# A change to a kernel

A Trainium2 kernel in raw Bass for eight cores. Each change is traced through the code before it is run; then its result is given, and at the end why.

## The inputs

From the reference program:

~~~python
D_MODEL = 1024
BATCH = 1
SEQ = 1024
DEPTH = 1
CONV_CH = D_MODEL
CONV_WIDTH = 31
HEAD_DIM = 128
HEADS_PER_GROUP = 4
ATTN_GROUPS = ((128, 1), (512, 4), (2048, 16))
N_GROUPS = len(ATTN_GROUPS)
N_ATTN_HEADS = HEADS_PER_GROUP * N_GROUPS
ATTN_WIDTH = N_ATTN_HEADS * HEAD_DIM
ATTN_OUT_WIDTH = HEADS_PER_GROUP * HEAD_DIM
BLOCK = 128
D_FF = 2816
EPS = 1e-6
IN_WIDTH = 2 * CONV_CH + 3 * ATTN_WIDTH + 2 * D_MODEL
kernel_name = "hybrid_conformer_dilated_attn_block"
_drawn_inputs = setup_inputs
def setup_inputs(seed: int = 0) -> dict:
    key = jax.random.key(seed)
    ks = jax.random.split(key, 24)
    def w(k, shape, fan_in):
        return jax.random.normal(k, shape, jnp.float32) * (fan_in ** -0.5)
    def gain(k, shape):
        return 1.0 + 0.02 * jax.random.normal(k, shape, jnp.float32)
    def small(k, shape):
        return 0.02 * jax.random.normal(k, shape, jnp.float32)
    Lr = DEPTH
    return {
        "x": jax.random.normal(ks[0], (BATCH, SEQ, D_MODEL), jnp.float32),
        "ffn1_norm": gain(ks[1], (Lr, D_MODEL)),
        "ffn1_w_gate": w(ks[2], (Lr, D_MODEL, D_FF), D_MODEL),
        "ffn1_w_up": w(ks[3], (Lr, D_MODEL, D_FF), D_MODEL),
        "ffn1_w_down": w(ks[4], (Lr, D_FF, D_MODEL), D_FF),
        "mix_norm": gain(ks[5], (Lr, D_MODEL)),
        "w_in": w(ks[6], (Lr, D_MODEL, IN_WIDTH), D_MODEL),
        "conv_dw_kernel": w(ks[7], (Lr, CONV_WIDTH, CONV_CH), CONV_WIDTH),
        "conv_dw_bias": small(ks[8], (Lr, CONV_CH)),
        "conv_ln_gain": gain(ks[9], (Lr, CONV_CH)),
        "conv_ln_bias": small(ks[10], (Lr, CONV_CH)),
        "conv_w_out": w(ks[11], (Lr, CONV_CH, D_MODEL), CONV_CH),
        "attn_w_out": w(ks[12], (Lr, ATTN_OUT_WIDTH, D_MODEL), ATTN_OUT_WIDTH),
        "w_o": w(ks[13], (Lr, D_MODEL, D_MODEL), D_MODEL),
        "ffn2_norm": gain(ks[14], (Lr, D_MODEL)),
        "ffn2_w_gate": w(ks[15], (Lr, D_MODEL, D_FF), D_MODEL),
        "ffn2_w_up": w(ks[16], (Lr, D_MODEL, D_FF), D_MODEL),
        "ffn2_w_down": w(ks[17], (Lr, D_FF, D_MODEL), D_FF),
        "final_norm": gain(ks[18], (D_MODEL,)),
    }
def setup_inputs(seed=0):
    import zlib
    import numpy as np
    out = dict(_drawn_inputs(seed))
    spreads = {}
    factors = {'ffn1_norm': 6.014,
     'mix_norm': 6.257,
     'conv_dw_bias': 34.26,
     'conv_ln_gain': 172.755,
     'conv_ln_bias': 177.68,
     'ffn2_norm': 28.902,
     'final_norm': 24.284}
    for name, (base, spread) in spreads.items():
        noise = np.random.default_rng([zlib.crc32(name.encode()), seed]).standard_normal(out[name].shape)
        drawn = base * np.exp(spread * noise) if base else spread * noise
        out[name] = __import__('jax').numpy.asarray(drawn.astype(out[name].dtype))
    for name, factor in factors.items():
        out[name] = (out[name] * factor).astype(out[name].dtype)
    return out
~~~

## The kernel

This version passes the check below. Parts that the changes do not touch are left out, as marked.

~~~python
from contextlib import ExitStack
import numpy as np
import concourse.bass as bass
from concourse import mybir
F32 = mybir.dt.float32
F32R = mybir.dt.float32r
ALU = mybir.AluOpType
ACT = mybir.ActivationFunctionType
AXX = mybir.AxisListType.X
CORES = 8
P = 128
SEQ = 1024
D_MODEL = 1024
KT = D_MODEL // P
D_FF = 2816
FT = D_FF // P
TAPS = 31
CONV_STEPS = KT * TAPS
SLOTS = 4
GROUPS = 3
DILATION = (1, 4, 16)
SCALE = float(P) ** -0.5
EPS = 1e-6
MASKED = 1e30
WINDOW = 2 * P
OWN = 3 * P
TOKENS = 704
PART = TOKENS // 2
NEAR = 320
NEAR_EACH = 192
CONV_FROM = 48
CONV_EACH = NEAR_EACH - CONV_FROM
SPAN = ((NEAR, TOKENS), (P, 4 * P), (0, 4 * P))
BLOCKS = tuple((hi - lo) // P for lo, hi in SPAN)
KEYS = sum(hi - lo for lo, hi in SPAN)
KEY_AT = (0, 384, 768, KEYS)
TOKEN_BLOCKS = (0, P, 2 * P, 3 * P, NEAR, NEAR + P, NEAR + 2 * P)
FIRST_BLOCK = (4, 1, 0)
OWN_BLOCK = 3
CHUNKS = (4, 2, 4, 4, 4, 4)
PLAIN = CHUNKS[0]
FIRST_TILE = tuple(sum(CHUNKS[:c]) for c in range(len(CHUNKS)))
GRANULE = 512
RING = 10
STAGE = 7
G_TILE, G_DOWN, LOADS = [], [], []
D_TILE, D_DOWN = [], []
_g = 0
for _c, _n in enumerate(CHUNKS):
    for _i in range(_n):
        G_TILE.append(_g)
        D_TILE.append(len(LOADS))
        _w = STAGE if _c else 4
        LOADS.append((_g, _w))
        _g += _w
    G_DOWN.append(_g)
    D_DOWN.append(len(LOADS))
    for _ in range(2):
        LOADS.append((_g, 4))
        _g += 4
G_END = _g
N_LOADS = len(LOADS)
LANDED = []
for _d, (_, _w) in enumerate(LOADS):
    _n = 32 if _w == STAGE else 16
    LANDED.append(_n + (LANDED[_d - 2] if _d >= 2 else 0))
F_OPS = []
for _d, (_g, _w) in enumerate(LOADS):
    _down = [_c for _c in range(len(CHUNKS)) if _d - D_DOWN[_c] in (0, 1)]
    _wide = CHUNKS[_down[0]] * P if _down else GRANULE
    _at = 0 if _w == STAGE else 3
    _first = 0
    while _first < _w:
        _n = min(2, _w - _first, RING - (_g + _first) % RING)
        if _first % 2:
            _n = 1
        F_OPS.append((_d, _at + _first, _g + _first, _n, _wide))
        _first += _n
FF2 = (512,) * 5 + (256,)
WO_ORDER = ((0, 0), (1, 0), (0, 1), (1, 1), (2, 0), (2, 1), (3, 0), (3, 1))
WO_LAST = tuple(WO_ORDER.index((j, 1)) for j in range(4))
_next = 0
def _take(n):
    global _next
    _next += n
    return _next - n
S_V, S_K = [()] * GROUPS, [0] * GROUPS
S_V[2] = (_take(1), _take(1), _take(1))
S_U = _take(2 * KT)
S_V[2] += (_take(1),)
S_Q = [_take(4) for _ in range(GROUPS)]
for _g in (2, 1, 0):
    S_K[_g] = _take(4)
for _g in (1, 0):
    S_V[_g] = tuple(_take(1) for _ in range(4))
S_GATES = _take(2 * KT)
S_ATTN = _take(SLOTS)
S_CONV = _take(KT)
S_WO = _take(KT)
S_UP2, S_DOWN2 = [], []
for _n in range(len(FF2) + 1):
    if _n < len(FF2):
        S_UP2.append(_take(KT if FF2[_n] == 512 else KT // 2))
    if _n >= 1:
        S_DOWN2.append(_take(FF2[_n - 1] // P))
N_SLABS = _next
N_DMAS = N_SLABS // 2
SLAB = 1024
N_RAW = 3
N_W = RING // 2
EXTRA_FROM = ((S_V[0][3] + N_W) // 2 + N_RAW, (S_CONV + N_W) // 2 + N_RAW + 2, (S_WO + N_W) // 2 + N_RAW + 3)
EXTRA_SLOTS = ((3, 4), (5,), (6, 7, 8))
SLOT, LAST_IN_SLOT, LOAD_NUMBER = [], [], []
_free = list(range(N_RAW))
for _d in range(N_DMAS):
    for _at, _slots in zip(EXTRA_FROM, EXTRA_SLOTS):
        if _d == _at:
            _free = list(_slots) + _free
    _slot = _free.pop(0)
    _free.append(_slot)
    _before = [_e for _e in range(_d) if SLOT[_e] == _slot]
    SLOT.append(_slot)
    LAST_IN_SLOT.append(_before[-1] if _before else None)
    LOAD_NUMBER.append(len(_before) + 1)
N_SLOTS = N_RAW + sum(len(_slots) for _slots in EXTRA_SLOTS)
X_BEFORE = (0, 4, 6, 7)
V_NORM1, V_MIX, V_NORM2, V_LNG, V_LNB, V_DWB = range(0, 48, 8)
V_TAPS = 48
N_VEC = V_TAPS + KT * TAPS
C_IDENT, C_MEAN = 0, P
N_CONST = 2 * P
N_SLOPES = SLOTS * GROUPS
BANK_USES, B_TILE, B_DOWN = [], [], []
for _c, _n in enumerate(CHUNKS):
    for _i in range(FIRST_TILE[_c], FIRST_TILE[_c] + _n):
        B_TILE.append(len(BANK_USES))
        if _i < PLAIN:
            BANK_USES += [("gate", _i)] * 2 + [("up", _i)] * 2
            if _i == 0:
                BANK_USES += [("mean", 0)] * 2
        else:
            BANK_USES += [(_what, _i - PLAIN) for _what in ("P6", "P1", "P7", "P5", "P4")]
    B_DOWN.append(len(BANK_USES))
    for _j in range(KT):
        BANK_USES += [("down", KT * _c + _j)] * 2
BANK_FROM = len(BANK_USES) % 8
N_DOWN1 = KT * len(CHUNKS)
FORM_T1, FORM_T3, FORM_T2, FORM_B21, FORM_T4, FORM_B11, FORM_B22 = range(7)
UNITS = [("q", 1), ("q", 2), ("q_t", 1), ("q", 3), ("q_t", 2), ("q_t", 3)] + [("k", _n + 1) for _n in range(SLOTS * GROUPS)]
Q_UNIT, Q_T_UNIT, K_UNIT = (0, 1, 3), (2, 4, 5), 6
def build_block(nc, x_in, w_slabs, vecs, consts, slopes_in, dists, final_gain, out):
    with ExitStack() as ctx:
        def alloc(name, shape, dt=F32, scope=ctx):
            return scope.enter_context(nc.sbuf_tensor(name, shape, dt))
        def sem(name):
            return ctx.enter_context(nc.semaphore(name))
        raw = alloc("raw", [P, 2 * STAGE, GRANULE])
        w_hi = alloc("w_hi", [P, RING, GRANULE], F32R)
        w_lo = alloc("w_lo", [P, RING, GRANULE], F32R)
        vec = alloc("vec", [P, N_VEC])
        const = alloc("const", [P, N_CONST])
        ident = const[:, C_IDENT:C_IDENT + P]
        mean_ones = const[:, C_MEAN:C_MEAN + P]
        slopes = alloc("slopes", [P, N_SLOPES])
        eps = alloc("eps", [P, 1])
        scores_odd = alloc("scores_odd", [P, KEYS])
        rstd = scores_odd[:, 0:TOKENS]
        tok_rstd = alloc("tok_rstd", [P, len(TOKEN_BLOCKS)])
        neg_max = alloc("neg_max", [P, SLOTS])
        denom = alloc("denom", [P, SLOTS])
        row_sq = alloc("row_sq", [P, 2, 2])
        row_rstd = alloc("row_rstd", [P, 2])
        with ExitStack() as model:
            h_hi = alloc("h_hi", [P, KT, TOKENS], F32R, model)
            h_lo = alloc("h_lo", [P, KT, TOKENS], F32R, model)
            t_hi = alloc("t_hi", [P, 3, 4, PART], F32R, model)
            t_lo = alloc("t_lo", [P, 3, 4, PART], F32R, model)
        with ExitStack() as attention:
            p_t = alloc("p_t", [P, KEYS], F32, attention)
            gates = alloc("gates", [P, 2, D_MODEL], F32, attention)
            a_hi = alloc("a_hi", [P, SLOTS, P], F32R, attention)
            a_lo = alloc("a_lo", [P, SLOTS, P], F32R, attention)
            n_hi = alloc("n_hi", [P, KT, P], F32R, attention)
            n_lo = alloc("n_lo", [P, KT, P], F32R, attention)
            late_raw = alloc("late_raw", [P, 2, 2 * SLAB], F32, attention)
            alloc("attention_rest", [P, 2 * KT * TOKENS - KEYS - 2 * D_MODEL - 2 * SLOTS * P - 2 * KT * P - 4 * SLAB], F32,
                  attention)
            v_tok = [alloc(f"v_tok{g}", [P, BLOCKS[g], SLOTS * P], F32, attention) for g in range(GROUPS)]
            x_own = alloc("x_own", [P, D_MODEL], F32, attention)
            dist = alloc("dist", [P, KEYS], F32, attention)
            y = alloc("y", [P, KT, P], F32, attention)
        with ExitStack() as second:
            last_raw = alloc("last_raw", [P, 3, 2 * SLAB], F32, second)
            alloc("attention_place", [P, 2 * KT * TOKENS - 6 * SLAB], F32, second)
            f2_hi = alloc("f2_hi", [P, FT, P], F32R, second)
            f2_lo = alloc("f2_lo", [P, FT, P], F32R, second)
            alloc("x_own_place", [P, sum(BLOCKS) * SLOTS * P + D_MODEL - 2 * FT * P], F32, second)
            later_raw = alloc("later_raw", [P, 2 * SLAB], F32, second)
        alloc("h_place", [P, 2 * KT * TOKENS + 24 * PART])
        with ExitStack() as ffn1:
            x_t = alloc("x_t", [P, KT, TOKENS], F32, ffn1)
            f_hi = alloc("f_hi", [P, max(CHUNKS), TOKENS], F32R, ffn1)
            f_lo = alloc("f_lo", [P, max(CHUNKS), TOKENS], F32R, ffn1)
            squares2 = alloc("squares2", [P, 2, TOKENS], F32, ffn1)
            gbuf, hid = squares2[:, 0], squares2[:, 1]
            acc = alloc("acc", [P, TOKENS], F32, ffn1)
            half_sum = acc[:, :].rearrange("p (h t) -> p h t", h=2)
        with ExitStack() as mixer:
            with ExitStack() as convolution:
                z = alloc("z", [P, KT, 2, CONV_EACH], F32, convolution)
            with ExitStack() as squares:
                y_square = alloc("y_square", [P, KT, P], F32, squares)
            alloc("z_place", [P, KT, 2, CONV_EACH], F32, mixer)
            with ExitStack() as gating:
                u_gate = alloc("u_gate", [P, 2, 2 * CONV_EACH], F32, gating)
                u_val = alloc("u_val", [P, 2, 2 * CONV_EACH], F32, gating)
            with ExitStack() as queries:
                q_tok = alloc("q_tok", [P, 2, SLOTS * P], F32, queries)
            scores_even = alloc("scores_even", [P, KEYS], F32, mixer)
            s_buf = (scores_even, scores_odd)
            ln_rstd = alloc("ln_rstd", [P, P], F32, mixer)
            k_t = [alloc(f"k_t{g}", [P, SLOTS, BLOCKS[g] * P], F32, mixer) for g in range(GROUPS)]
            q_t = [alloc(f"q_t{g}", [P, SLOTS, P], F32, mixer) for g in range(GROUPS)]
            own_hi = alloc("own_hi", [P, KT, P], F32R, mixer)
            own_lo = alloc("own_lo", [P, KT, P], F32R, mixer)
        with ExitStack() as last:
            mix_a = alloc("mix_a", [P, D_MODEL], F32, last)
            mix = alloc("mix", [P, D_MODEL], F32, last)
            m_hi = alloc("m_hi", [P, KT, P], F32R, last)
            m_lo = alloc("m_lo", [P, KT, P], F32R, last)
            x2 = alloc("x2", [P, D_MODEL], F32, last)
            h2_hi = alloc("h2_hi", [P, KT, P], F32R, last)
            h2_lo = alloc("h2_lo", [P, KT, P], F32R, last)
            g2 = alloc("g2", [P, 2, 512], F32, last)
            f2 = alloc("f2", [P, 2, 512], F32, last)
            gain_row = alloc("gain_row", [P, D_MODEL], F32, last)
            sq_row = alloc("sq_row", [P, 512], F32, last)
        ps = ctx.enter_context(nc.psum_tensor("ps", [P, 8, 512], F32))
        def pair(b):
            return ps[:, b % 8:b % 8 + 2, 0:PART]
        def part_bank(b):
            return ps[:, b % 8, 0:PART]
        def bank(n):
            return ps[:, (n + BANK_FROM) % 8, :]
        def parts(ap):
            return ap.rearrange("p (h t) -> p h t", h=2)
        def conv_columns(ap):
            return ap[:, NEAR:TOKENS].rearrange("p (s j) -> p s j", s=2)[:, :, CONV_FROM:NEAR_EACH]
        def two(ap):
            return ap.rearrange("p (s j) -> p s j", s=2)
        def quarter(b):
            return bank(b)[:, 0:2 * P]
        SET_A, SET_B = (7, 0, 1), (2, 3, 4)
        SCORE_BANKS = (SET_A, SET_A, SET_B, SET_A)
        WEIGHT_BANKS = (SET_A, SET_B, SET_A, SET_B)
        LN_BANK = 4
        U_BANK = ((4, 5), (6, 7))
        VALUE_BANKS = ((4, 5, 6), (6, 2, 3), (0, 1, 2, 3))
        GATE_BANKS, YA_BANKS = (5, 6), (0, 1)
        YC_BANK, TURN_BANK, WO_BANK = (5, 6, 7, 2), (3, 4, 3, 4), (0, 1, 5, 6)
        HIDDEN_BANKS, DOWN_BANKS = ((7, 2), (0, 1)), (5, 6)
        slab_loaded = [sem(f"slab_loaded{i}") for i in range(N_SLOTS)]
        first_landed = sem("first_landed")
        load_landed = [sem(f"load_landed{i}") for i in range(2)]
        granule_rounded, granule_split, granule_used = sem("granule_rounded"), sem("granule_split"), sem("granule_used")
        sums_made, product_ready = sem("sums_made"), sem("product_ready")
        p1_kept, u2_made, u3_made, c22_made, t5_made, c21_made, first_gate, w_made = (
            sem("p1_kept"), sem("u2_made"), sem("u3_made"), sem("c22_made"), sem("t5_made"), sem("c21_made"), sem("first_gate"),
            sem("w_made"))
        first_act, second_act = sem("first_act"), sem("second_act")
        normed, t1_made, t3_made, t2_made, t4_made = (
            sem("normed"), sem("t1_made"), sem("t3_made"), sem("t2_made"), sem("t4_made"))
        form_rounded, form_ready = sem("form_rounded"), sem("form_ready")
        slab_rounded, slab_split, slab_used = sem("slab_rounded"), sem("slab_split"), sem("slab_used")
        vec_loaded, const_loaded, slopes_loaded = sem("vec_loaded"), sem("const_loaded"), sem("slopes_loaded")
        dist_loaded, gain_loaded = sem("dist_loaded"), sem("gain_loaded")
        eps_made, table_loaded = sem("eps_made"), sem("table_loaded")
        x_loaded = [sem(f"x_loaded{d}") for d in range(KT)]
        prep_rounded, prep_ready = sem("prep_rounded"), sem("prep_ready")
        squared, square_added = sem("squared"), sem("square_added")
        mean_ready, rooted, rstd_ready = sem("mean_ready"), sem("rooted"), sem("rstd_ready")
        gate_ready, gate_scaled, gate_act, gate_weighted = (
            sem("gate_ready"), sem("gate_scaled"), sem("gate_act"), sem("gate_weighted"))
        up_ready, hid_made, f_rounded, f_ready = sem("up_ready"), sem("hid_made"), sem("f_rounded"), sem("f_ready")
        down_ready, down_added = sem("down_ready"), sem("down_added")
        x_turned, x_own_made = sem("x_turned"), sem("x_own_made")
        u_ready, u_scaled, u_gated, z_made = sem("u_ready"), sem("u_scaled"), sem("u_gated"), sem("z_made")
        conv_step = sem("conv_step")
        v_ready, v_made, k_ready, k_made = sem("v_ready"), sem("v_made"), sem("k_ready"), sem("k_made")
        own_made = sem("own_made")
        q_ready, q_made, q_turned, q_t_made = sem("q_ready"), sem("q_made"), sem("q_turned"), sem("q_t_made")
        y_mean_ready, y_centred, y_squared = sem("y_mean_ready"), sem("y_centred"), sem("y_squared")
        y_var_ready, y_rooted, y_inverted, y_scaled = (
            sem("y_var_ready"), sem("y_rooted"), sem("y_inverted"), sem("y_scaled"))
        y_biased, y_act, n_rounded, n_ready = sem("y_biased"), sem("y_act"), sem("n_rounded"), sem("n_ready")
        gates_ready, gates_kept, gates_act = sem("gates_ready"), sem("gates_kept"), sem("gates_act")
        scores_ready, biased, max_made, max_negated = (
            sem("scores_ready"), sem("biased"), sem("max_made"), sem("max_negated"))
        exp_made, denom_inverted, p_ready = sem("exp_made"), sem("denom_inverted"), sem("p_ready")
        p_turned, p_t_made = sem("p_turned"), sem("p_t_made")
        o_ready, a_rounded, a_ready = sem("o_ready"), sem("a_rounded"), sem("a_ready")
        yc_ready, yc_gated, ya_ready, ya_gated, mixed = (
            sem("yc_ready"), sem("yc_gated"), sem("ya_ready"), sem("ya_gated"), sem("mixed"))
        m_turned, m_rounded, m_ready = sem("m_turned"), sem("m_rounded"), sem("m_ready")
        wo_ready, x2_made, x2_turned, h2_rounded, h2_ready = (
            sem("wo_ready"), sem("x2_made"), sem("x2_turned"), sem("h2_rounded"), sem("h2_ready"))
        row_squared, row_summed, row_rooted, row_inverted = (
            sem("row_squared"), sem("row_summed"), sem("row_rooted"), sem("row_inverted"))
# ... lines 309 to 315 left out
        def flat(ap):
            return ap.rearrange("p a b -> p (a b)")
# ... lines 318 to 326 left out
        def raw_slab(s):
            return raw_slot(s // 2)[:, s % 2 * SLAB:(s % 2 + 1) * SLAB]
        def ring_slab(w, s):
            at = (G_END + 2 * s) % RING
            return flat(w[:, at:at + 2, :])
        def staged(d, first, n, wide=GRANULE):
            at = STAGE * (d % 2) + first
            return raw[:, at:at + n, 0:wide]
        def ringed(w, g, n, wide=GRANULE):
            return w[:, g % RING:g % RING + n, 0:wide]
        def spare(d):
            return flat(staged(d, 0, 3))[:, 0:4 * PART].rearrange("p (k t) -> p k t", k=4)
        first_part, second_part = slice(0, PART), slice(PART, TOKENS)
        def form(n, hi, t):
            if n in (FORM_T1, FORM_T2, FORM_T3):
                at = {FORM_T1: 0, FORM_T2: 1, FORM_T3: 2}[n]
                return t[:, at]
            k, part = {FORM_B11: (0, first_part), FORM_T4: (0, second_part), FORM_B21: (4, first_part),
                       FORM_B22: (4, second_part)}[n]
            return hi[:, k:k + 4, part]
        def form_hi(n):
            return form(n, h_hi, t_hi)
        def form_lo(n):
            return form(n, h_lo, t_lo)
        row_temp = squares2[:, :, :].rearrange("p a (h t) -> p (a h) t", h=2)
        def form_temp(n):
            if n == FORM_B11:
                return row_temp
            return spare({FORM_T1: 0, FORM_T3: 1, FORM_T2: 0, FORM_B21: 1, FORM_T4: 0, FORM_B22: 1}[n])
# ... lines 356 to 362 left out
                sp.dma_start(x_t[:, d], x_in[d]).then_inc(x_loaded[d], 16)
            for d in range(1, N_LOADS):
                if d < len(X_BEFORE):
                    sp.wait_ge(x_loaded[X_BEFORE[d]], 16)
                if d == 2:
                    sp.dma_start(const[:, :], consts).then_inc(const_loaded, 16)
                if d >= 2:
                    sp.wait_ge(granule_split, sum(LOADS[d - 2]))
                if LOADS[d][1] == STAGE:
                    if d == D_TILE[PLAIN]:
                        sp.wait_ge(form_ready, FORM_T4 + 1)
                    elif d == D_TILE[PLAIN] + 1:
                        sp.wait_ge(form_ready, FORM_B22 + 1)
                    sp.dma_start(flat(staged(d, 1, 1)), w_slabs[d][:, 0:GRANULE]).then_inc(load_landed[d % 2], 16)
                    sp.dma_start(flat(staged(d, 4, 3)), w_slabs[d][:, GRANULE:4 * GRANULE]).then_inc(load_landed[d % 2], 16)
                else:
                    sp.dma_start(flat(staged(d, 3, 4)), w_slabs[d]).then_inc(load_landed[d % 2], 16)
                if d == 4:
                    sp.dma_start(slopes[:, :], slopes_in).then_inc(slopes_loaded, 16)
            for d in range(N_DMAS):
                if d < N_RAW:
                    sp.wait_ge(granule_split, sum(LOADS[min(N_LOADS - 2 + d, N_LOADS - 1)]))
                else:
                    if d == EXTRA_FROM[0]:
                        sp.wait_ge(v_ready, sum(BLOCKS))
                    if d == EXTRA_FROM[1]:
                        sp.wait_ge(n_ready, 1)
                    if d == EXTRA_FROM[2]:
                        sp.wait_ge(yc_gated, 4)
                        sp.wait_ge(ya_gated, 2)
                    if LAST_IN_SLOT[d] is not None:
                        sp.wait_ge(slab_split, 2 * LAST_IN_SLOT[d] + 2)
                sp.dma_start(raw_slot(d), w_slabs[N_LOADS + d]).then_inc(slab_loaded[SLOT[d]], 16)
                if d == 2 * N_RAW:
                    sp.wait_ge(product_ready, 7 * (FT - PLAIN))
                    sp.dma_start(dist[:, :], dists).then_inc(dist_loaded, 16)
            for h in range(2):
                sp.wait_ge(final_made[h], 1)
                sp.dma_start(out[:, h * 512:(h + 1) * 512], mix[:, h * 512:(h + 1) * 512]).then_inc(out_stored, 16)
            sp.wait_ge(out_stored, 32)
        @block.gpsimd
        def _(pool):
            p = nc.gpsimd
            def add_squares(n):
                for i in range(KT):
                    pool.wait_ge(squared, KT * n + i + 1)
                    if i == 0:
                        if n:
                            pool.wait_ge(mean_ready, 1)
                            pool.wait_ge(w_made, FT - PLAIN)
                        p.tensor_copy(acc[:, :], squares2[:, i % 2]).then_inc(square_added, 1)
                    else:
                        pool.wait_ge(square_added, KT * n + i)
                        p.tensor_tensor(acc[:, :], acc[:, :], squares2[:, i % 2], ALU.add).then_inc(square_added, 1)
            add_squares(0)
            add_squares(1)
            pool.wait_ge(prep_ready, 2 * KT)
            pool.wait_ge(rstd_ready, 3)
            own = slice(OWN, OWN + P)
            p.tensor_copy(own_hi[:, :, :], h_hi[:, :, own].bitcast(F32)).then_inc(own_made, 1)
            p.tensor_copy(own_lo[:, :, :], h_lo[:, :, own].bitcast(F32)).then_inc(own_made, 1)
            for i in range(KT):
                pool.wait_ge(u_gated, i + 1)
                pool.wait_ge(u_scaled, 2 * i + 2)
                p.tensor_tensor(z[:, i].rearrange("p s j -> p (s j)"), u_val[:, i % 2], u_gate[:, i % 2],
                                ALU.mult).then_inc(z_made, 1)
            pool.wait_ge(y_scaled, 1)
            for i in range(KT):
                p.tensor_scalar(y[:, i, :], y[:, i, :], vec[:, V_LNG + i:V_LNG + i + 1], vec[:, V_LNB + i:V_LNB + i + 1],
                                ALU.mult, ALU.add).then_inc(y_biased, 1)
            pool.wait_ge(o_ready, SLOTS)
            pool.wait_ge(gates_ready, 4)
            pool.dma_start(gain_row[:, :], final_gain.to_broadcast([P, D_MODEL])).then_inc(gain_loaded, 16)
            for j in range(4):
                at = slice(j * 256, (j + 1) * 256)
                pool.wait_ge(ya_gated, j // 2 + 1)
                pool.wait_ge(yc_gated, j + 1)
                p.tensor_tensor(mix[:, at], mix[:, at], mix_a[:, at], ALU.add).then_inc(mixed, 1)
        @block.tensor
        def _(pe):
            def products(dst, left, right, start, stop):
                first = pe.matmul(dst, left[0], right[0], start=start, stop=False)
                pe.matmul(dst, left[0], right[1], start=False, stop=False)
                return first, pe.matmul(dst, left[1], right[0], start=False, stop=stop)
            def weights(s, cols):
                return ring_slab(w_hi, s)[:, cols], ring_slab(w_lo, s)[:, cols]
            def cols(k, width=P):
                return slice(k * width, (k + 1) * width)
            def opened(s, first, before=1):
                first.then_inc(slab_used if s else granule_used, before)
            def wait_bank(b):
                if b >= 8:
                    what, n = BANK_USES[b - 8]
                    freed = {"gate": gate_scaled, "up": hid_made, "down": down_added, "mean": rooted, "P6": u2_made,
                             "P1": first_gate, "P7": u3_made, "P5": w_made, "P4": c21_made}[what]
                    pe.wait_ge(freed, n + 1)
            def both_parts(b, g, k, moving, start, stop):
                hi, lo = w_hi[:, g % RING, cols(k)], w_lo[:, g % RING, cols(k)]
                m_hi, m_lo = moving
                dst = [pair(b)[:, h] for h in range(2)]
                part = [cols(h, PART) for h in range(2)]
                first = None
                for h in range(2):
                    at = pe.matmul(dst[h], hi, m_hi[:, part[h]], start=start, stop=False)
                    first = first or at
                    pe.matmul(dst[h], hi, m_lo[:, part[h]], start=False, stop=False)
                for h in range(2):
                    end = pe.matmul(dst[h], lo, m_hi[:, part[h]], start=False, stop=stop)
                return first, end
            def statistics(n, dst):
                pe.wait_ge(const_loaded, 16)
                pe.wait_ge(square_added, KT * (n + 1))
                for h in range(2):
                    end = pe.matmul(dst(h), mean_ones, acc[:, cols(h, PART)], start=True, stop=True)
                return end
            for k0 in range(0, KT, 4):
                for w, done in enumerate((gate_ready, up_ready)):
                    g = 2 * w + k0 // 4
                    pe.wait_ge(granule_split, 2 * w + 2)
                    for k in range(k0, k0 + 4):
                        pe.wait_ge(prep_ready, k + 1)
                        _, end = both_parts(B_TILE[0] + 2 * w, g, k % 4, (h_hi[:, k], h_lo[:, k]), k == 0, k == KT - 1)
                    if k0 + 4 == KT:
                        end.then_inc(done, 1)
            statistics(0, lambda h: pair(B_TILE[0] + 4)[:, h]).then_inc(mean_ready, 1)
            def plain_tile(i):
                for w, done in enumerate((gate_ready, up_ready)):
                    b = B_TILE[i] + 2 * w
                    wait_bank(b)
                    for k in range(KT):
                        g = G_TILE[i] + 2 * w + k // 4
                        pe.wait_ge(granule_split, g + 1)
                        first, end = both_parts(b, g, k % 4, (h_hi[:, k], h_lo[:, k]), k == 0, k == KT - 1)
                        if k % 4 == 0:
                            first.then_inc(granule_used, 4 if g == 4 else 1)
                    end.then_inc(done, 1)
            def product(dst, g, n, start, stop):
                pe.wait_ge(granule_split, g + 1)
                pe.wait_ge(form_ready, n + 1)
                m_hi, m_lo = form_hi(n), form_lo(n)
                for k in range(4):
                    hi, lo = w_hi[:, g % RING, cols(k)], w_lo[:, g % RING, cols(k)]
                    at = pe.matmul(dst, hi, m_hi[:, k], start=start and k == 0, stop=False)
                    if k == 0:
                        at.then_inc(granule_used, 1)
                    pe.matmul(dst, hi, m_lo[:, k], start=False, stop=False)
                    end = pe.matmul(dst, lo, m_hi[:, k], start=False, stop=stop and k == 3)
                end.then_inc(product_ready, 1)
            def seven_products(i):
                g, b, n = G_TILE[i], B_TILE[i], i - PLAIN
                wait_bank(b)
                product(part_bank(b), g, FORM_T2, True, True)
                wait_bank(b + 1)
                product(part_bank(b + 1), g + 1, FORM_B11, True, True)
                wait_bank(b + 2)
                product(part_bank(b + 2), g + 2, FORM_T3, True, True)
                wait_bank(b + 3)
                product(part_bank(b + 3), g + 3, FORM_T1, True, True)
                wait_bank(b + 4)
                product(part_bank(b + 4), g + 4, FORM_T4, True, True)
                pe.wait_ge(p1_kept, n + 1)
                product(part_bank(b + 1), g + 5, FORM_B21, True, True)
                pe.wait_ge(t5_made, n + 1)
                product(part_bank(b + 3), g + 6, FORM_B22, True, True)
            def early(n):
                return 3 if n == 2 else 2
            def down_part(c, j, first_f, end_f):
                n, b, g = CHUNKS[c], B_DOWN[c] + 2 * j, G_DOWN[c] + j
                if first_f == 0:
                    wait_bank(b)
                    pe.wait_ge(granule_split, g + 1)
                for f in range(first_f, end_f):
                    pe.wait_ge(f_ready, FIRST_TILE[c] + f + 1)
                    first, end = both_parts(b, g, f, (f_hi[:, f], f_lo[:, f]), f == 0, f == n - 1)
                    if f == (n - 1 if 1 <= j < early(n) else 0):
                        first.then_inc(granule_used, 1)
                if end_f == n:
                    end.then_inc(down_ready, 1)
            for c, n in enumerate(CHUNKS):
                for i in range(max(1, FIRST_TILE[c]), FIRST_TILE[c] + n):
                    if i < PLAIN:
                        plain_tile(i)
                    else:
                        seven_products(i)
                for j in range(early(n)):
                    down_part(c, j, 0, n - 1)
                for j in range(early(n)):
                    down_part(c, j, n - 1, n)
                for j in range(early(n), KT):
                    down_part(c, j, 0, n)
            def value_slab(g, j, banks):
                s = S_V[g][j]
                pe.wait_ge(slab_split, s + 1)
                for kk in range(2):
                    k = 2 * j + kk
                    if g == 2:
                        pe.wait_ge(prep_ready, KT + k + 1)
                    for b in range(BLOCKS[g]):
                        t = slice(SPAN[g][0] + b * P, SPAN[g][0] + (b + 1) * P)
                        first, end = products(bank(banks[b]), (h_hi[:, k, t], h_lo[:, k, t]),
                                              weights(s, cols(kk, 512)), k == 0, k == KT - 1)
                        if kk == 0 and b == 0:
                            opened(s, first)
                        if k == KT - 1:
                            end.then_inc(v_ready, 1)
            pe.wait_ge(down_added, N_DOWN1 - 2)
            value_slab(2, 0, (0, 1, 2, 3))
            value_slab(2, 1, (0, 1, 2, 3))
            pe.wait_ge(down_added, N_DOWN1)
            statistics(1, lambda h: bank(4 + h)[:, 0:PART])
            for b, t in enumerate(TOKEN_BLOCKS):
                end = pe.matmul(bank(4)[:, PART + b:PART + b + 1], acc[:, t:t + P], mean_ones[:, 0:1],
                                start=True, stop=True)
            end.then_inc(mean_ready, 1)
            for d in range(KT):
                end = pe.transpose(bank(6 + d // 4)[:, cols(d % 4)], x_t[:, d, OWN:OWN + P], ident)
            end.then_inc(x_turned, 1)
            value_slab(2, 2, (0, 1, 2, 3))
            for i in range(KT):
                for w in range(2):
                    s, b = S_U + 2 * i + w, U_BANK[i % 2][w]
                    if i == 0:
                        pe.wait_ge(prep_ready, 2 * KT)
                        pe.wait_ge(rooted, 4)
                    elif i == 1:
                        pe.wait_ge(x_own_made, 2)
                    else:
                        pe.wait_ge(u_scaled, 2 * (i - 2) + w + 1)
                    pe.wait_ge(slab_split, s + 1)
                    for k in range(KT):
                        first, end = products(two(bank(b)[:, 0:2 * CONV_EACH]), weights(s, cols(k)),
                                              (conv_columns(h_hi[:, k]), conv_columns(h_lo[:, k])), k == 0, k == KT - 1)
                        if k == 0:
                            opened(s, first)
                    end.then_inc(u_ready, 1)
            value_slab(2, 3, (0, 1, 2, 3))
            def wait_read(what, count):
                pe.wait_ge({"q": q_made, "q_t": q_t_made, "k": k_made}[what], count)
            def wait_unit(n):
                if n < 4:
                    pe.wait_ge(u_scaled, 2 * (KT - 2) + n + 1)
                elif n < 8:
                    pe.wait_ge(v_made, n - 4 + 1)
                else:
                    wait_read(*UNITS[n - 8])
            def queries(g):
                wait_unit(Q_UNIT[g])
                for j in range(4):
                    s = S_Q[g] + j
                    pe.wait_ge(slab_split, s + 1)
                    for kk in range(2):
                        k = 2 * j + kk
                        first, end = products(bank(4 + Q_UNIT[g]), (own_hi[:, k], own_lo[:, k]),
                                              weights(s, cols(kk, 512)), k == 0, k == KT - 1)
                        if kk == 0:
                            opened(s, first)
                end.then_inc(q_ready, 1)
            def turn_queries(g):
                pe.wait_ge(q_made, g + 1)
                wait_unit(Q_T_UNIT[g])
                for m in range(SLOTS):
                    end = pe.transpose(bank(4 + Q_T_UNIT[g])[:, cols(m)], q_tok[:, g % 2, cols(m)], ident)
                end.then_inc(q_turned, 1)
            def key_head(g, m):
                (lo, hi), s, n = SPAN[g], S_K[g] + m, K_UNIT + (2 - g) * SLOTS + m
                wait_unit(n)
                pe.wait_ge(slab_split, s + 1)
                for k in range(KT):
                    first, end = products(bank(4 + n)[:, 0:hi - lo], weights(s, cols(k)),
                                          (h_hi[:, k, lo:hi], h_lo[:, k, lo:hi]), k == 0, k == KT - 1)
                    if k == 0:
                        opened(s, first)
                end.then_inc(k_ready, 1)
            pe.wait_ge(own_made, 2)
            queries(0)
            queries(1)
            turn_queries(0)
            queries(2)
            turn_queries(1)
            for g in (2, 1, 0):
                for m in range(SLOTS):
                    key_head(g, m)
                    if g == 2 and m == 0:
                        turn_queries(2)
            def channel_mean(done):
                src = y if done is y_mean_ready else y_square
                for i in range(KT):
                    end = pe.matmul(bank(LN_BANK)[:, 0:P], mean_ones, src[:, i, :], start=(i == 0), stop=(i == KT - 1))
                end.then_inc(done, 1)
            def scores(m):
                if m == 0:
                    pe.wait_ge(k_made, SLOTS * GROUPS)
                    pe.wait_ge(q_t_made, GROUPS)
                elif m == 1:
                    pe.wait_ge(biased, GROUPS)
                elif m == 2:
                    pe.wait_ge(v_made, sum(BLOCKS))
                else:
                    pe.wait_ge(p_t_made, 3)
                    pe.wait_ge(a_ready, 1)
                for g in range(GROUPS):
                    end = pe.matmul(bank(SCORE_BANKS[m][g])[:, 0:BLOCKS[g] * P], q_t[g][:, m, :], k_t[g][:, m, :],
                                    start=True, stop=True)
                    end.then_inc(scores_ready, 1)
            def turn_weights(m):
                pe.wait_ge(p_ready, m + 1)
                pe.wait_ge(biased, GROUPS * (2, 3, 4, 4)[m])
                if m == 3:
                    pe.wait_ge(y_rooted, 1)
                if m >= 2:
                    pe.wait_ge(a_ready, m - 1)
                for n in range(KEYS // P):
                    end = pe.transpose(bank(WEIGHT_BANKS[m][n // 4])[:, cols(n % 4)], s_buf[m % 2][:, cols(n)], ident)
                    if n % 4 == 3 or n == KEYS // P - 1:
                        end.then_inc(p_turned, 1)
            def attend(m):
                pe.wait_ge(v_made, sum(BLOCKS))
                pe.wait_ge(p_t_made, 3 * (m + 1))
                n = 0
                for g in range(GROUPS):
                    for b in range(BLOCKS[g]):
                        end = pe.matmul(bank(WEIGHT_BANKS[m][0])[:, 0:P], v_tok[g][:, b, cols(m)], p_t[:, cols(n)],
                                        start=(n == 0), stop=(n == KEYS // P - 1))
                        n += 1
                end.then_inc(o_ready, 1)
            def rows_slab(s, left, banks, start, stop, done):
                pe.wait_ge(slab_split, s + 1)
                for h in range(2):
                    first, end = products(bank(banks[h]), left, weights(s, cols(h, 512)), start, stop)
                    if h == 0:
                        opened(s, first)
                    if stop:
                        end.then_inc(done, 1)
            def gate_slabs(w, first, end):
                if first == 0:
                    if w:
                        pe.wait_ge(gates_kept, 2)
                    else:
                        pe.wait_ge(v_made, sum(BLOCKS))
                for k in range(first, end):
                    rows_slab(S_GATES + w * KT + k, (own_hi[:, k], own_lo[:, k]), GATE_BANKS, k == 0, k == KT - 1, gates_ready)
# ... lines 704 to 739 left out
            def turn_mixed(j):
                pe.wait_ge(mixed, j + 1)
                if j >= 2:
                    pe.wait_ge(m_ready, j - 1)
                for i in range(2):
                    end = pe.transpose(quarter(TURN_BANK[j])[:, cols(i)], mix[:, cols(2 * j + i)], ident)
                end.then_inc(m_turned, 1)
# ... lines 747 to 761 left out
            def turn_residual(j):
                pe.wait_ge(x2_made, j + 1)
                if j >= 2:
                    pe.wait_ge(h2_ready, 2 * (j - 1))
                for i in range(2):
                    end = pe.transpose(quarter(TURN_BANK[j])[:, cols(i)], x2[:, cols(2 * j + i)], ident)
                end.then_inc(x2_turned, 1)
# ... lines 769 to 820 left out
            def down_chunk(n):
                pe.wait_ge(f2_ready, n + 1)
                for i in range(FF2[n] // P):
                    f = 4 * n + i
                    if n + 2 == len(FF2) and i == 2:
                        turn_hidden(n + 1)
                    rows_slab(S_DOWN2[n] + i, (f2_hi[:, f], f2_lo[:, f]), DOWN_BANKS, f == 0, f == FT - 1, down2_ready)
# ... lines 828 to 847 left out
        def _(act):
# ... lines 849 to 882 left out
            def at_slab(s):
                split_until(s + N_W)
            def square(n, i):
                if i >= 2:
                    act.wait_ge(square_added, KT * n + i - 1)
                a.activation(squares2[:, i % 2], x_t[:, i], ACT.Square).then_inc(squared, 1)
# ... lines 889 to 900 left out
            def round_form(n):
                a.activation(form_hi(n), form_temp(n), ACT.Copy).then_inc(form_rounded, 1)
            def round_hidden1(i):
                act.wait_ge(hid_made, i + 1)
                a.activation(f_hi[:, i - FIRST_TILE[chunk_of(i)]], hid, ACT.Copy).then_inc(f_rounded, 1)
            def chunk_of(i):
                return max(c for c in range(len(CHUNKS)) if FIRST_TILE[c] <= i)
            def second_gate(i):
                act.wait_ge(w_made, i - PLAIN + 1)
                a.activation(gbuf[:, second_part], gbuf[:, second_part], ACT.Silu).then_inc(second_act, 1)
# ... lines 911 to 931 left out
            round_form(FORM_B22)
            for c, n in enumerate(CHUNKS):
                for i in range(max(PLAIN, FIRST_TILE[c]), FIRST_TILE[c] + n):
                    if i > FIRST_TILE[c]:
# ... lines 936 to 951 left out
                for j in range(KT):
                    split_to(G_DOWN[c] + j + RING)
                    if c == len(CHUNKS) - 1:
                        act.wait_ge(down_added, KT * c + j + 1)
                        square(1, j)
# ... lines 957 to 967 left out
            def keep_values(g, n0):
                for b in range(BLOCKS[g]):
                    t = FIRST_BLOCK[g] + b
                    act.wait_ge(v_ready, n0 + b + 1)
                    a.activation(v_tok[g][:, b, :], bank(VALUE_BANKS[g][b]), ACT.Copy,
                                 scale=tok_rstd[:, t:t + 1]).then_inc(v_made, 1)
# ... lines 974 to 990 left out
            def keep_turned_queries(g):
                act.wait_ge(q_turned, g + 1)
                a.activation(q_t[g][:, :, :], bank(4 + Q_T_UNIT[g]).rearrange("p (m t) -> p m t", m=SLOTS),
                             ACT.Copy).then_inc(q_t_made, 1)
# ... lines 995 to 1004 left out
            def exponentials(m):
                act.wait_ge(max_negated, m + 1)
                a.activation(s_buf[m % 2][:, :], s_buf[m % 2][:, :], ACT.Exp, bias=neg_max[:, m:m + 1], scale=SCALE,
                             accum_out=denom[:, m:m + 1]).then_inc(exp_made, 1)
            def normalise(m):
                act.wait_ge(denom_inverted, m + 1)
                a.activation(s_buf[m % 2][:, :], s_buf[m % 2][:, :], ACT.Copy,
                             scale=denom[:, m:m + 1]).then_inc(p_ready, 1)
            def keep_turned_weights(m):
                for n in range(3):
                    width = min(512, KEYS - 512 * n)
                    act.wait_ge(p_turned, 3 * m + n + 1)
                    a.activation(p_t[:, 512 * n:512 * n + width], bank(WEIGHT_BANKS[m][n])[:, 0:width],
                                 ACT.Copy).then_inc(p_t_made, 1)
            def round_output(m):
                act.wait_ge(o_ready, m + 1)
                a.activation(a_hi[:, m, :], bank(WEIGHT_BANKS[m][0])[:, 0:P], ACT.Copy).then_inc(a_rounded, 1)
# ... lines 1022 to 1096 left out
            def gate_hidden(n):
                act.wait_ge(gate2_ready, n + 1)
                if n >= 2:
                    act.wait_ge(f2_made, n - 1)
                a.activation(g2[:, n % 2, 0:FF2[n]], bank(HIDDEN_BANKS[n % 2][0])[:, 0:FF2[n]], ACT.Silu,
                             scale=row_rstd[:, 0:1]).then_inc(gate2_act, 1)
            def round_hidden(n):
                tiles = FF2[n] // P
                act.wait_ge(f2_turned, n + 1)
                a.activation(f2_hi[:, 4 * n:4 * n + tiles, :],
                             bank(TURN_BANK[n % 2])[:, 0:FF2[n]].rearrange("p (i t) -> p i t", i=tiles),
                             ACT.Copy).then_inc(f2_rounded, 1)
# ... lines 1109 to 1126 left out
        def _(dve):
# ... lines 1128 to 1130 left out
            def split_to(g):
                while ops_done[0] < len(F_OPS) and F_OPS[ops_done[0]][2] < g:
                    d, at, first, n, wide = F_OPS[ops_done[0]]
                    dve.wait_ge(granule_rounded, first + n)
                    v.tensor_tensor(ringed(w_lo, first, n, wide), staged(d, at, n, wide),
                                    ringed(w_hi, first, n, wide).bitcast(F32), ALU.subtract).then_inc(granule_split, n)
                    ops_done[0] += 1
            def split_until(n):
                split_to(G_END)
                for s in range(done[0], min(n, N_SLABS)):
                    dve.wait_ge(slab_rounded, s + 1)
                    v.tensor_tensor(ring_slab(w_lo, s), raw_slab(s), ring_slab(w_hi, s).bitcast(F32),
                                    ALU.subtract).then_inc(slab_split, 1)
                    done[0] = s + 1
            def at_slab(s):
                split_until(s + N_W)
# ... lines 1147 to 1164 left out
            def normalise(dst, k0, n, part):
                for k in range(n):
                    v.scalar_tensor_tensor(dst[:, k], x_t[:, k0 + k, part], vec[:, V_NORM1 + k0 + k:V_NORM1 + k0 + k + 1],
                                           rstd[:, part], ALU.mult, ALU.mult).then_inc(normed, 1)
            def rest_of_form(n):
                dve.wait_ge(form_rounded, n + 1)
                v.tensor_tensor(form_lo(n), form_temp(n), form_hi(n).bitcast(F32), ALU.subtract).then_inc(form_ready, 1)
# ... lines 1172 to 1217 left out
            def first_sums(i):
                d = D_TILE[i]
                dve.wait_ge(load_landed[d % 2], LANDED[d])
                at = STAGE * (d % 2)
                v.tensor_tensor(staged(d, 2, 2), raw[:, at + 1:at + 5:3, :],
                                staged(d, 6, 1).broadcast_to([P, 2, GRANULE]), ALU.add).then_inc(sums_made, 1)
            def second_sum(i):
                d = D_TILE[i]
                dve.wait_ge(sums_made, 3 * (i - PLAIN) + 1)
                v.tensor_tensor(staged(d, 0, 1), staged(d, 3, 1), staged(d, 1, 1), ALU.add).then_inc(sums_made, 1)
            def third_sum(i):
                d = D_TILE[i]
                dve.wait_ge(sums_made, 3 * (i - PLAIN) + 2)
                v.tensor_tensor(staged(d, 6, 1), staged(d, 0, 1), staged(d, 5, 1), ALU.add).then_inc(sums_made, 1)
            def second_gate(i):
                n, b = i - PLAIN, B_TILE[i]
                dve.wait_ge(product_ready, 7 * n + 7)
                dve.wait_ge(t5_made, n + 1)
                v.tensor_tensor(gbuf[:, second_part], part_bank(b + 3), gbuf[:, second_part], ALU.add).then_inc(w_made, 1)
            def make_hidden(i):
                n = i - PLAIN
                dve.wait_ge(c21_made, n + 1)
                dve.wait_ge(first_act, n + 1)
                dve.wait_ge(second_act, n + 1)
                v.tensor_tensor(hid, hid, gbuf, ALU.mult).then_inc(hid_made, 1)
            def rest_of_hidden1(i, f):
                dve.wait_ge(f_rounded, i + 1)
                v.tensor_tensor(f_lo[:, f], hid, f_hi[:, f].bitcast(F32), ALU.subtract).then_inc(f_ready, 1)
            for c, n in enumerate(CHUNKS):
                for i in range(max(PLAIN, FIRST_TILE[c]), FIRST_TILE[c] + n):
                    g, b, u = G_TILE[i], B_TILE[i], i - PLAIN
# ... lines 1249 to 1279 left out
                last = FIRST_TILE[c] + n - 1
                following = CHUNKS[c + 1] if c + 1 < len(CHUNKS) else 0
                if c:
                    second_gate(last)
# ... lines 1284 to 1354 left out
            def keep_keys(g, m):
                (lo, hi), n = SPAN[g], (2 - g) * SLOTS + m
                dve.wait_ge(k_ready, n + 1)
                v.tensor_tensor(k_t[g][:, m, :], bank(4 + K_UNIT + n)[:, 0:hi - lo], rstd[:, lo:hi],
                                ALU.mult).then_inc(k_made, 1)
# ... lines 1360 to 1365 left out
            def over_tiles(ap):
                return ap.unsqueeze(1).broadcast_to([P, KT, P])
# ... lines 1368 to 1381 left out
            def invert_sum(m):
                dve.wait_ge(exp_made, m + 1)
                v.reciprocal(denom[:, m:m + 1], denom[:, m:m + 1]).then_inc(denom_inverted, 1)
            def rest_of_output(m):
                dve.wait_ge(a_rounded, m + 1)
                v.tensor_tensor(a_lo[:, m, :], bank(WEIGHT_BANKS[m][0])[:, 0:P], a_hi[:, m, :].bitcast(F32),
                                ALU.subtract).then_inc(a_ready, 1)
# ... lines 1389 to 1437 left out
            def rest_of_mixed(j):
                dve.wait_ge(m_rounded, j + 1)
                v.tensor_tensor(m_lo[:, 2 * j:2 * j + 2, :], quarter(TURN_BANK[j]).rearrange("p (i t) -> p i t", i=2),
                                m_hi[:, 2 * j:2 * j + 2, :].bitcast(F32), ALU.subtract).then_inc(m_ready, 1)
# ... lines 1442 to 1451 left out
            def rest_of_h2(j):
                dve.wait_ge(h2_rounded, 2 * j + 2)
                for k in (2 * j, 2 * j + 1):
                    v.scalar_tensor_tensor(h2_lo[:, k, :], quarter(TURN_BANK[j])[:, k % 2 * P:k % 2 * P + P],
                                           vec[:, V_NORM2 + k:V_NORM2 + k + 1], h2_hi[:, k, :].bitcast(F32),
                                           ALU.mult, ALU.subtract).then_inc(h2_ready, 1)
# ... lines 1458 to 1466 left out
            def row_factor(n):
                dve.wait_ge(row_squared, 2 * n + 2)
                v.tensor_tensor(row_sq[:, n, 0:1], row_sq[:, n, 0:1], row_sq[:, n, 1:2], ALU.add).then_inc(row_summed, 1)
                dve.wait_ge(row_rooted, n + 1)
                v.reciprocal(row_rstd[:, n:n + 1], row_rstd[:, n:n + 1]).then_inc(row_inverted, 1)
# ... lines 1472 to 1481 left out
            def rest_of_hidden(n):
                tiles = FF2[n] // P
                dve.wait_ge(f2_rounded, n + 1)
                v.tensor_tensor(f2_lo[:, 4 * n:4 * n + tiles, :],
                                bank(TURN_BANK[n % 2])[:, 0:FF2[n]].rearrange("p (i t) -> p i t", i=tiles),
                                f2_hi[:, 4 * n:4 * n + tiles, :].bitcast(F32), ALU.subtract).then_inc(f2_ready, 1)
# ... lines 1488 to 1522 left out
def _column_tokens(core):
    end = WINDOW * (core // 2 + 1) + core % 2
    own = end - 2 * np.arange(4 * P, 0, -1)
    return np.concatenate([own, own[NEAR:] - 1])
def _distances(core):
# ... lines 1528 to 1530 left out
    for g, (lo, hi) in enumerate(SPAN):
# ... lines 1532 to 1534 left out
        valid = (key >= 0) & (back >= 0) & (back % DILATION[g] == 0) & (steps <= P)
        cols.append(np.where(valid, steps, MASKED))
    return np.concatenate(cols, axis=1).astype(np.float32)
def _columns(w, first):
    return w[:, first:first + P].reshape(KT, P, P).transpose(1, 0, 2).reshape(P, SLAB)
def _loads(t):
    gate, up, down = (t[n][0] for n in ("ffn1_w_gate", "ffn1_w_up", "ffn1_w_down"))
    for c, n in enumerate(CHUNKS):
        first = FIRST_TILE[c]
        for i in range(first, first + n):
# ... lines 1545 to 1558 left out
    def pairs_of_rows(first):
        rows = w_in[:, first:first + 512].reshape(4, 2, P, 512)
        for j in range(4):
            yield rows[j].transpose(1, 0, 2).reshape(P, SLAB)
    def heads(g):
        for m in range(SLOTS):
            yield _columns(w_in, q0 + width + (g * SLOTS + m) * P)
    def values(g):
        yield from pairs_of_rows(q0 + 2 * width + g * SLOTS * P)
# ... lines 1568 to 1604 left out
def kernel(**inputs):
# ... lines 1606 to 1625 left out
    for core in range(CORES):
        x_cols = np.zeros((D_MODEL, TOKENS), np.float32)
        for col, token in enumerate(_column_tokens(core)):
            if token >= 0:
                x_cols[:, col] = t["x"][0, token]
        in_maps.append({"x_in": x_cols.reshape(KT, P, TOKENS), "dists": _distances(core), **shared})
    nc = _bacc.Bacc("TRN2", target_bir_lowering=False, num_devices=CORES)
    names = ("x_in", "w_slabs", "vecs", "consts", "slopes_in", "dists", "final_gain")
    args = [nc.dram_tensor(n, in_maps[0][n].shape, F32, kind="ExternalInput").ap() for n in names]
    out = nc.dram_tensor("out_rows", (P, D_MODEL), F32, kind="ExternalOutput").ap()
# ... lines 1636 to 1638 left out
    for core in range(CORES):
# ... lines 1640 to 1643 left out
~~~

## The check

Each version is built for the chip and then run in the instruction-level simulator with its race detector on. The run must end, and the outputs must be finite and agree with the reference within bounds. A version can fail by a data race, a semaphore race, a deadlock, NaN or inf, wrong values, a read of memory that it has not written, or a refusal by the build. The simulator fills memory that was never written with NaN and refuses most reads of bytes that still belong to an earlier tile.

## Change 1, to the kernel above

~~~diff
--- before.py
+++ after.py
@@ -37,7 +37,7 @@
 TOKEN_BLOCKS = (0, P, 2 * P, 3 * P, NEAR, NEAR + P, NEAR + 2 * P)
 FIRST_BLOCK = (4, 1, 0)
 OWN_BLOCK = 3
-CHUNKS = (4, 2, 4, 4, 4, 4)
+CHUNKS = (4, 4, 4, 4, 3, 3)
 PLAIN = CHUNKS[0]
 FIRST_TILE = tuple(sum(CHUNKS[:c]) for c in range(len(CHUNKS)))
 GRANULE = 512
@@ -140,6 +140,8 @@
                 BANK_USES += [("mean", 0)] * 2
         else:
             BANK_USES += [(_what, _i - PLAIN) for _what in ("P6", "P1", "P7", "P5", "P4")]
+    if len(BANK_USES) % 2:
+        BANK_USES.append(BANK_USES[-8])
     B_DOWN.append(len(BANK_USES))
     for _j in range(KT):
         BANK_USES += [("down", KT * _c + _j)] * 2
@@ -525,11 +527,13 @@
                 pe.wait_ge(t5_made, n + 1)
                 product(part_bank(b + 3), g + 6, FORM_B22, True, True)
             def early(n):
-                return 3 if n == 2 else 2
+                return 3 if n == 3 else 2
             def down_part(c, j, first_f, end_f):
                 n, b, g = CHUNKS[c], B_DOWN[c] + 2 * j, G_DOWN[c] + j
                 if first_f == 0:
                     wait_bank(b)
+                    if BANK_USES[b - 8] != BANK_USES[b - 7]:
+                        wait_bank(b + 1)
                     pe.wait_ge(granule_split, g + 1)
                 for f in range(first_f, end_f):
                     pe.wait_ge(f_ready, FIRST_TILE[c] + f + 1)
~~~

### Trace

1. Hunks in order.
 - `CHUNKS` becomes (4, 4, 4, 4, 3, 3). It drives `FIRST_TILE`, `LOADS`, `F_OPS`, `BANK_USES`, `BANK_FROM`, `f_hi` and every chunk loop.
 - An odd-length `BANK_USES` gets one padding entry copied from index -8, before `B_DOWN`.
 - `early` returns 3 for n == 3 instead of n == 2.
 - `down_part` also waits for bank b + 1 when the two previous uses differ.

2. Totals. 4+4+4+4+3+3 = 22 = `FT`. `FIRST_TILE` is 0, 4, 8, 12, 16, 19. Granules: 24 + 3·36 + 2·29 = 190; before, 24 + 22 + 4·36 = 190. `G_END` is unchanged, as is `N_LOADS` = 22 + 12 = 34. The `ring_slab` phase and the last two loads (g = 182, 186) stay, so the hand-over to slabs keeps its counts. `max(CHUNKS)` stays 4, so no buffer grows.

3. Does a chunk of five loads upset staging? Chunk 4 starts at d = 24 with down loads 27 and 28; chunk 5 starts at d = 29. The old chunks all had an even load count, so D_DOWN[4] = 27 is a new parity. `staged`, `load_landed[d % 2]` and `LANDED` all index by d itself, and reuse of a half waits `granule_split, sum(LOADS[d - 2])`. Parity is carried, not assumed.

4. Do odd granule starts break `F_OPS`? g = 153: 153 % 10 = 3 gives operations of 2 and 2. g = 157: 2, then at 159 `RING - 9` = 1, then `_first` = 3 is odd and gives 1. For tile g = 139: 1, 1, 2, 2, 1. No operation crosses the ring end. Down width is 384, and `cols(f)` with f < 3 reads columns 0 to 383 only. The packing in `_loads` is partly left out and is not judged.

5. Bank numbers. Chunk 0 ends at 34. Chunk 1 tiles are 34, 39, 44, 49 with down 54; chunk 2 starts at 70, chunk 3 at 106. Chunk 4 tiles are 142, 147, 152, ending at 157, which is odd; the pad makes B_DOWN[4] = 158. Chunk 5 tiles are 174, 179, 184, ending at 189; the pad makes B_DOWN[5] = 190, ending at 206. Every down base is even, so `pair` never slices 7:9.

6. Is the padding entry the true last user? Index 157 copies 149, which is ("P7", 13), and both are physical bank 5. The next writer of bank 5 is 165, in j = 3 with b = 164. It compares BANK_USES[156] = ("P4", 14) with [157] = ("P7", 13); they differ, so `wait_bank(b + 1)` waits `u3_made` >= 14. Index 189 likewise copies 181, ("P7", 16), for bank 197. Both are named correctly.

7. The remaining down waits for chunk 4: j = 0 waits P5 and P4 of tile 17; j = 1 waits P6 and P1 of tile 18; j = 2 waits P7 and P5 of tile 18; j = 4 meets equal "down" entries, so one wait covers both banks. The second bank of each mixed pair is now covered explicitly.

8. Could early j = 2 deadlock, since it waits `u3_made` and `w_made` of the last tile before f = 2 runs? `second_gate(last)` needs `product_ready` and `t5_made`, both downstream of products already issued. The form combinations feed `hid`, so they precede the last `f_ready`, which PE needs anyway. No printed producer waits on that chunk's `down_ready`.

9. Granule accounting with early = 3: j = 0 increments at f = 0, j = 1 and 2 at f = 2, j = 3 at f = 0. Until the last hidden tile arrives `granule_used` stands at G_DOWN + 1, as with two early parts, which permits granules through G_DOWN + 9. Part j = 2 needs only G_DOWN + 3. The splitting order in the middle of the ACT and DVE loops is partly left out; the earlier two-tile chunk also opened three parts.

10. Reuse of `f_hi` across chunks: `hid_made` for the next chunk needs its products, issued after all downs on PE. The Trainium skill's TensorE page says matmuls complete in program order, so the reads are over.

11. `BANK_FROM` goes from 4 to 206 % 8 = 6. The last two downs occupy physical 2-3 and 4-5, which are bank(4) to bank(7). `value_slab` uses bank(0) to bank(3) after `down_added, N_DOWN1 - 2`; the statistics wait `N_DOWN1`. The relative layout is kept.

12. No printed line yields a fault. The riskiest new access is down part j = 3 writing bank 165 past the padding; `wait_bank(b + 1)` with the copied entry closes it. Remaining risk lies in left-out lines using `following` and `_loads`. The forecast is a pass.

Verdict before the run: it passes the check (chance of passing: 79 in 100).

### Result

The version passed the check.

## Why change 1 passed

A near version failed with a data race:

~~~text
PsumBankConflict: PSUM bank conflict (core 0): PE WRITE(ps) and the earlier DVE READ(ps) both use PSUM bank 1, partitions 0-31, and nothing orders them: the earlier instruction is DVE instruction #363 and engine PE is only synchronized with DVE instructions through #361.
Prior Instruction I-8348 : DVE TensorTensor wait:S[product_ready]>=104 out=[dt.float32@squares2_set:[[1408, 128], [1, 352]]] in=[dt.float32@ps_set+512:[[4096, 128], [1, 352]], dt.float32@squares2_set:[[1408, 128], [1, 352]]] op=AluOpType.add  update:S[first_gate]++1
[cut]
~~~

From that version to this one:

~~~diff
--- before.py
+++ after.py
@@ -533,4 +533,6 @@
                 if first_f == 0:
                     wait_bank(b)
+                    if BANK_USES[b - 8] != BANK_USES[b - 7]:
+                        wait_bank(b + 1)
                     pe.wait_ge(granule_split, g + 1)
                 for f in range(first_f, end_f):
~~~

Shortening the last two chunks to three tiles shifts how bank uses pair up for the down products. Chunk 4's tiles start at banks 142, 147 and 152, and its padded down base is 158. Down part j = 1 has b = 160, so it overwrites the banks of uses 152 and 153: P6 and P1 of tile 18 (n = 14). `wait_bank(b)` alone waits only for `u2_made` >= 15.

The added `wait_bank(b + 1)` waits for `first_gate` >= 15, which is incremented by the last reader of use 153. The comparison is true there, since the two entries differ.

The near version lacks exactly those two lines. Its message shows the DVE read that increments `first_gate`, waits for `product_ready` >= 104 = 7·14 + 6 and uses PSUM bank 1 = 153 % 8. PE was synchronized only through #361, while the read is #363. The PE instruction's own line is cut, but the next PE write of bank 1 after use 153 is use 161, in part j = 1.

In the earlier kernel every P1 that a down part overwrote was the first member of its pair: uses 40 and 41 are P1 and P7, so `wait_bank(b)` named `first_gate` itself. The deciding rule, from the message and the PSUM page, is that a PE write and a DVE read of one bank and quadrant must be ordered.

On a chip. No chip run of this version is shown, and a pass in the simulator leaves that open.

The trace in hindsight. The forecast was right. Step 7 decided it: "j = 1 waits P6 and P1 of tile 18" is the pair whose missing half raced in the near version.

Step 12 is false in "The riskiest new access is down part j = 3 writing bank 165". Part j = 3 is issued after the early parts have waited for `f_ready` of tile 18, and the earlier P7 read is of tile 17; the access that raced belongs to use 161, in j = 1. Step 9 is false in "`granule_used` stands at G_DOWN + 1": granule 4 adds 4 and each later granule adds 1, so the first matmul of granule G_DOWN brings the count to G_DOWN, and the limit of G_DOWN + 9 that the step draws fits that count with a ring of 10. The numbers in steps 2 to 6 and 11 recount correctly.

Part j = 2 (uses 154 and 155, P7 and P5) likely needed `w_made` in the same way; no run names it. Steps 4 and 9 leaned on left-out lines for `_loads` and the splitting order; the pass settles those doubts for the simulator.

To carry over. When a change of chunk sizes shifts which bank uses fall together under one two-bank write, list both former users of each pair and check that the wait covers the later reader, not only the first bank's.
